# A change to a kernel

A Trainium2 kernel in Tile. Each change is traced through the code before it is run; then its result is given, and at the end why.

## The inputs

From the reference program:

~~~python
D_MODEL = 1024
BATCH = 1
SEQ = 2048
DEPTH = 2
CHUNK = 64
TM_HEAD = 64
TM_WIDTH = D_MODEL // 2
TM_HEADS = TM_WIDTH // TM_HEAD
TM_DECAY_RANK = 64
TM_AICL_RANK = 64
TM_LN_EPS = 64e-5
SC_WIDTH = D_MODEL // 2
SC_KERNEL = 3
CF_WIDTH = D_MODEL // 2
CF_KERNEL = 31
SSD_HEAD = 64
SSD_WIDTH = D_MODEL // 2
SSD_HEADS = SSD_WIDTH // SSD_HEAD
SSD_STATE = 128
SSD_GROUPS = 2
SSD_HPG = SSD_HEADS // SSD_GROUPS
SSD_CONV = 4
SSD_XBC = SSD_WIDTH + 2 * SSD_GROUPS * SSD_STATE
TM_COLS = 4 * TM_WIDTH + TM_DECAY_RANK + TM_AICL_RANK
SC_COLS = 4 * SC_WIDTH
EVEN_COLS = TM_COLS + SC_COLS
CF_COLS = 3 * CF_WIDTH
SSD_COLS = SSD_WIDTH + SSD_XBC + SSD_HEADS
ODD_COLS = CF_COLS + SSD_COLS
NORM_EPS = 1e-6
kernel_name = "hybrid_rwkv7_shortconv_conformer_ssd_trunk"
_first_inputs = setup_inputs
_narrow_inputs = setup_inputs
~~~

The reference program's inputs, by name, type and shape:

~~~text
x: float32 [1, 2048, 1024]
c: float32 [1, 1024]
ada_w: float32 [2, 1024, 3072]
ada_b: float32 [2, 3072]
norm_pre: float32 [2, 1024]
norm_post: float32 [2, 1024]
ev_w_in: float32 [1, 1024, 4224]
ev_w_out: float32 [1, 1024, 1024]
tm_mu: float32 [1, 2176]
tm_w0: float32 [1, 512]
tm_w2: float32 [1, 64, 512]
tm_a0: float32 [1, 512]
tm_a2: float32 [1, 64, 512]
tm_k_k: float32 [1, 8, 64]
tm_k_a: float32 [1, 8, 64]
tm_r_k: float32 [1, 8, 64]
tm_lnx_g: float32 [1, 512]
tm_lnx_b: float32 [1, 512]
sc_conv_w: float32 [1, 3, 512]
od_w_in: float32 [1, 1024, 3080]
od_w_out: float32 [1, 1024, 1024]
cf_conv_w: float32 [1, 31, 512]
cf_conv_b: float32 [1, 512]
cf_ln_g: float32 [1, 512]
cf_ln_b: float32 [1, 512]
ssd_conv_w: float32 [1, 4, 1024]
ssd_conv_b: float32 [1, 1024]
ssd_dt_bias: float32 [1, 8]
ssd_a_log: float32 [1, 8]
ssd_d: float32 [1, 8]
ssd_norm_g: float32 [1, 512]
~~~

## The kernel

This version passes the check below. Parts that the changes do not touch are left out, as marked.

~~~python
from contextlib import ExitStack
import numpy as np
import concourse.bass as bass
import concourse.tile as tile
from concourse import mybir
from concourse._compat import with_exitstack
F32 = mybir.dt.float32
F32R = mybir.dt.float32r
BF16 = mybir.dt.bfloat16
AF = mybir.ActivationFunctionType
ALU = mybir.AluOpType
AX = mybir.AxisListType
PSUM = bass.MemoryType.PSUM
DRAM = bass.MemoryType.DRAM
P = 128
D = 1024
KT = D // P
HALF = 1024
BL = 512
# ... lines 20 to 27 left out
_OFF = {}
# ... lines 29 to 34 left out
_COFF = {}
# ... lines 36 to 55 left out
class Job:
    def __init__(self, src, evac, pre=None, mm=None, keep=None, when=None):
        self.src, self.evac, self.pre, self.mm, self.keep, self.when = src, evac, pre, mm, keep, when
class Clock:
# ... lines 60 to 62 left out
    def spend(self, eng, op, args, kw):
        size = [int(np.prod(x.shape[1:])) for x in (*args, *kw.values()) if hasattr(x, "shape")]
        n = max(size, default=0)
        if eng == "P":
            per = 2 if op == "transpose" else 1 if kw["rhs"].dtype == F32R else 4
            n = P if op == "transpose" else int(np.prod(kw["rhs"].shape[1:]))
            self.now = self.chain = max(self.now, self.chain) + max(per * n, 64) / 2400
            return
        if eng == "D":
# ... lines 72 to 92 left out
class Core:
    def __init__(self, nc, clock):
        self.vector, self.scalar, self.gpsimd = (Metered(e, n, clock) for e, n in ((nc.vector, "V"), (nc.scalar, "A"), (nc.gpsimd, "G")))
        self.tensor, self.sync = Metered(nc.tensor, "P", clock), Metered(nc.sync, "D", clock)
class Feed:
    def __init__(self, trunk, order):
        self.trunk, self.jobs = trunk, [o[0] for o in order if not callable(o)]
        self.raw, self.w, self.made = [], {}, None
    def fetch(self):
        if self.jobs and len(self.raw) < 2 and (not self.jobs[0].when or self.jobs[0].when()):
            job = self.jobs.pop(0)
            self.raw.append((job, self.trunk.parts(job.src) if isinstance(job.src, list) else self.trunk.raw(job.src)))
    def prepare(self):
# ... lines 106 to 108 left out
        if self.raw and len(self.w) < 2:
            job, r = self.raw.pop(0)
            if isinstance(job.src, list):
                self.w[job] = r if job.mm else self.trunk.picked(r)
            else:
                w = self.trunk.split_w(r)
# ... lines 115 to 117 left out
class Trunk:
    def __init__(self, ctx, tc, I, out, T, dbg=None):
        self.clock, self.due, self.rings, self.inuse = Clock(), {}, {}, set()
        self.ctx, self.tc, self.nc, self.I, self.out, self.T = ctx, tc, Core(tc.nc, self.clock), I, out, T
        self.NH = T // HALF
        self.quick, self.ev, self.aux, self.bg, self.post, self.tail, self.urgent, self.slow = ([] for _ in range(8))
        self.held, self.waiting = False, 0
# ... lines 125 to 127 left out
        pool = lambda n, b, **k: ctx.enter_context(tc.tile_pool(name=n, bufs=b, **k))
        self.const = pool("const", 1)
        self.act = pool("act", 1)
        self.act_free = [self.act.tile([P, 2, KT * BL], F32R, name=f"act{n}") for n in range(2)]
        self.wp = pool("wp", 6)
        self.xp = pool("xp", 2)
        self.small = pool("small", 3)
        self.pp = pool("pp", 3, space=PSUM)
        self.tr = pool("tr", 2, space=PSUM)
# ... lines 137 to 139 left out
    def step(self, queue):
        held = False
        if queue:
            gen, c = queue[0], self.clock
            lag = self.lag[0 if queue is self.bg else 1 if queue is self.ev or queue is self.quick else 2 if queue is not self.slow else 3]
            if self.gated and (self.due.get(gen, 0) > c.now or c.lag("V") > (lag if queue is not self.slow else SLOWV) or c.lag("A") > 2 * lag or c.lag("G") > 4 * lag):
                return self.held
            c.chain = 0.0
            try:
                held = next(gen)
                self.due[gen] = c.chain and c.chain + self.slack[queue is self.bg]
            except StopIteration:
                self.due.pop(gen, None)
                queue.pop(0)
            c.chain = 0.0
        return held
    def evacuate(self, job, bl, ps, counts=True):
        rest = job.evac(bl, ps)
        if rest is not None:
            while next(rest, None) == "blocked":
                yield
            self.waiting -= counts
            yield
            yield from rest
        else:
            self.waiting -= counts
            yield
    def side(self):
        if self.urgent and not self.held:
            self.step(self.urgent)
        else:
            self.held = self.step(self.slow)
    def later(self, n, f):
        self.stores.append((self.ticks + n, f))
    def tick(self):
        self.ticks += 1
        while self.stores and self.stores[0][0] <= self.ticks:
            self.stores.pop(0)[1]()
        for queue in (self.bg, self.quick, self.ev, self.aux, self.post, self.tail):
            self.step(queue)
        self.side()
    def wait(self):
        self.clock.now += 0.2
        self.tick()
    def drain(self, *queues):
        while any(queues) or self.stores:
            self.wait()
    def ready(self, made, key):
        while key not in made:
# ... lines 189 to 198 stand in the diff
    def now(self, steps):
        while True:
            try:
                next(steps)
            except StopIteration as e:
                return e.value
            self.wait()
    def pause(self, n):
        for _ in range(1 if self.gated else n):
            yield
    def free(self, t):
        self.inuse.remove(id(t))
    def col(self, name, a=0, b=None):
        lo, hi = _OFF[name]
        return self.cp[:, lo + a:(hi if b is None else lo + b)]
    def cst(self, name):
        lo, hi = _COFF[name]
        return self.cc[:, lo:hi]
    def setup(self):
        nc, I = self.nc, self.I
        self.cp = self.const.tile([P, NCOL], F32, name="cp")
        nc.sync.dma_start(out=self.cp, in_=I["cols"])
        self.cc = self.const.tile([P, NCONST], F32, name="cc")
        nc.scalar.dma_start(out=self.cc, in_=I["consts"][:, :NCONST])
        self.ident = self.cst("ident")
        d = self.const.tile([P, 80], F32, name="derived")
        self.derived = d
        n = [0]
        def take(w):
            n[0] += w
            return d[:, n[0] - w:n[0]]
        V = nc.vector
        self.omu = take(17)
        V.tensor_scalar(out=self.omu, in0=self.col("mu"), scalar1=-1.0, scalar2=1.0, op0=ALU.mult, op1=ALU.add)
        self.hw0, self.ha0 = take(4), take(4)
        V.tensor_scalar(out=self.hw0, in0=self.col("w0"), scalar1=0.5, scalar2=None, op0=ALU.mult)
        V.tensor_scalar(out=self.ha0, in0=self.col("a0"), scalar1=0.5, scalar2=None, op0=ALU.mult)
        self.hka, self.omhka = take(4), take(4)
        V.tensor_scalar(out=self.hka, in0=self.col("k_a"), scalar1=0.5, scalar2=None, op0=ALU.mult)
        V.tensor_scalar(out=self.omhka, in0=self.col("k_a"), scalar1=-0.5, scalar2=1.0, op0=ALU.mult, op1=ALU.add)
        self.nkk = take(4)
        V.tensor_scalar(out=self.nkk, in0=self.col("k_k"), scalar1=-1.0, scalar2=None, op0=ALU.mult)
        self.lnxg8 = take(4)
        V.tensor_scalar(out=self.lnxg8, in0=self.col("lnx_g"), scalar1=8.0, scalar2=None, op0=ALU.mult)
        self.hsdb = take(8)
        V.tensor_scalar(out=self.hsdb, in0=self.col("sd_b"), scalar1=0.5, scalar2=None, op0=ALU.mult)
        self.hcfg, self.hcflb = take(4), take(4)
        V.tensor_scalar(out=self.hcfg, in0=self.col("cf_g"), scalar1=0.5, scalar2=None, op0=ALU.mult)
        V.tensor_scalar(out=self.hcflb, in0=self.col("cf_lb"), scalar1=0.5, scalar2=None, op0=ALU.mult)
        self.carry = self.const.tile([P, 17 + 8], F32, name="carry")
        V.memset(self.carry, 0.0)
        self.ones = self.const.tile([P, P], F32, name="ones")
        V.memset(self.ones, 1.0)
        self.nhalf = self.const.tile([P, 16], F32, name="nhalf")
        V.memset(self.nhalf, -0.5)
        self.gp = {}
        self.mod = [self.const.tile([P, 24], F32, name=f"mod{l}") for l in range(2)]
        self.gs = [self.const.tile([P, 16], F32, name=f"gs{l}") for l in range(2)]
        NBLK = self.T // BL
        self.y = [[self.dram.tile([4, 2, P, 2, BL], F32, name=f"y{l}_{b}") for b in range(NBLK)] for l in range(2)]
# ... lines 259 to 265 stand in the diff
        self.w1 = [[self.dram.tile([P, 2, BL], F32, name=f"w1_{j}_{z}") for z in range(2)] for j in range(24)]
        self.x1 = [self.dram.tile([P, D], F32, name=f"x1_{t}") for t in range(self.T // P)]
    def mod_tile(self, l, j, r):
        nc = self.nc
        m = self.mod[l][:, j:j + 1]
        nc.vector.scalar_tensor_tensor(out=r, in0=r, scalar=0.5, in1=self.cact, op0=ALU.mult, op1=ALU.mult, accum_out=m)
        nc.vector.tensor_tensor(out=m, in0=m, in1=self.col("ada_b", 24 * l + j, 24 * l + j + 1), op=ALU.add)
        if 8 <= j < 16:
            nc.vector.scalar_tensor_tensor(out=self.gs[l][:, j - 8:j - 7], in0=m, scalar=1.0,
                                           in1=self.col("norm_pre", 8 * l + j - 8, 8 * l + j - 7), op0=ALU.add, op1=ALU.mult)
        if j >= 16:
            nc.vector.tensor_tensor(out=self.gs[l][:, j - 8:j - 7], in0=m, in1=self.col("norm_post", 8 * l + j - 16, 8 * l + j - 15),
                                    op=ALU.mult)
    def modulation(self, l, tiles, spread):
        for j in tiles:
            r = self.raw(self.I["ada_w"][l, j], "h")
            for _ in range(spread):
                yield True
            self.mod_tile(l, j, r)
            yield
    def gate_row(self, l):
        nc = self.nc
        V = nc.vector
        gs = self.gs[l]
        dg = self.xp.tile([P, 8, P], F32, name="h")
        V.tensor_tensor(out=dg, in0=self.ident.unsqueeze(1).broadcast_to([P, 8, P]),
                        in1=gs[:, 8:16].unsqueeze(2).broadcast_to([P, 8, P]), op=ALU.mult)
        gp = self.const.tile([P, D], F32, name="gp")
        for hb in range(2):
            ps = yield from self.take("tr", [P, BL], 2)
            for q in range(4):
                nc.tensor.matmul(ps[:, q * P:(q + 1) * P], lhsT=self.ones, rhs=dg[:, hb * 4 + q], start=True, stop=True)
            V.tensor_copy(gp[:, hb * BL:(hb + 1) * BL], ps)
            self.free(ps)
            yield True
        self.gp[l] = gp
    def raw(self, src, tag="x", pool=None, bufs=2):
        r = (pool or self.xp).tile([P, D], F32, name=tag, bufs=bufs)
        self.nc.sync.dma_start(out=r if len(src.shape) == 2 else r.rearrange("p (k t) -> p k t", k=src.shape[1]), in_=src)
        return r
    def split(self, hi, lo, raw, eng=None):
        self.nc.scalar.copy(out=hi, in_=raw)
        (eng or self.nc.gpsimd).tensor_tensor(out=lo, in0=raw, in1=hi.bitcast(F32), op=ALU.subtract)
    def w_tile(self):
        return self.wp.tile([P, 2, BL], F32R, name="w")
    def split_w(self, r):
        w = []
        for z in range(2):
            t = self.w_tile()
            self.split(t[:, 0], t[:, 1], r[:, z * BL:(z + 1) * BL])
            w.append(t)
        return w
    def keep_parts(self, parts, w):
        for z in range(2):
            self.nc.sync.dma_start(out=parts[z], in_=w[z].bitcast(F32))
    def picked(self, w):
        return lambda i, k: w[k // 4][:, i, (k % 4) * P:(k % 4 + 1) * P]
    def parts(self, src):
        w = []
        for part in src:
            t = self.w_tile()
            self.nc.sync.dma_start(out=t.bitcast(F32), in_=part)
            w.append(t)
# ... lines 329 to 352 stand in the diff
            self.nc.tensor.matmul(ps, lhsT=w(i, k), rhs=a[:, j, k * BL:(k + 1) * BL],
                                  start=(k == 0 and i + j == 0), stop=(k == KT - 1 and i == 1))
            yield
    def proj(self, ps, w, a, key):
        n = 0
        for k in range(KT):
            while self.slices.get(key, KT) <= k:
                self.wait()
            for _ in self.proj_part(ps, w, a, k):
                n += 1
                if n % self.pace == 0:
                    self.tick()
    def run_jobs(self, order, feed):
        more = lambda n: any(not callable(o) and o[2] == order[n][2] for o in order[n + 1:])
        for n, o in enumerate(order):
            if callable(o):
                o()
                continue
            job, bl, key = o
            while job not in feed.w:
                feed.fetch()
                feed.prepare()
                if job not in feed.w:
                    self.wait()
            a = self.ready(self.h, key)
            if job.pre:
                job.pre(bl)
            while self.waiting > 2:
                self.wait()
            ps = self.pp.tile([P, BL], F32, name="pp")
            feed.prepare()
            feed.fetch()
            self.clock.chain = 0.0
            if job.mm:
                job.mm(ps, feed.w[job], a)
            else:
                self.proj(ps, feed.w[job], a, key)
            del feed.w[job]
            if not more(n):
                self.act_free.append(a)
            self.waiting += 1
            self.ev.append(self.evacuate(job, bl, ps))
            if len(self.ev) == 1:
                self.step(self.ev)
    def norm_rows(self, x):
        self.scale_rows(x, (yield from self.row_norm(x, self.nc.vector)))
    def row_norm(self, x, eng):
# ... lines 400 to 408 left out
        self.rstd(ss, D, 1e-6)
        return ss
    def scale_rows(self, x, ss):
        for part in x if isinstance(x, tuple) else (x,):
            self.nc.scalar.mul(out=part, in_=part, mul=ss)
    def to_columns(self, l, a, xs, d0, nd, off, eng=None):
        nc = self.nc
        n = len(xs) * P
        ps = yield from self.take("tr", [P, BL], 2, True)
        for dd in range(nd):
            for q, x in enumerate(xs):
                nc.tensor.transpose(out=ps[:, dd * n + q * P:dd * n + (q + 1) * P], in_=self.part(x, d0 + dd), identity=self.ident)
        for dd in range(nd):
            d = d0 + dd
            o = slice(d * BL + off, d * BL + off + n)
            src, hi, lo = ps[:, dd * n:(dd + 1) * n], a[:, 0, o], a[:, 1, o]
            gain, shift = self.gs[l][:, d:d + 1], self.mod[l][:, d:d + 1]
            if l == 0 and n < BL:
                nc.vector.tensor_scalar(out=src, in0=src, scalar1=gain, scalar2=shift, op0=ALU.mult, op1=ALU.add)
            else:
                nc.scalar.activation(out=src, in_=src, func=AF.Identity, scale=gain, bias=shift)
            nc.scalar.copy(out=hi, in_=src)
            nc.vector.tensor_tensor(out=lo, in0=src, in1=hi.bitcast(F32), op=ALU.subtract)
        self.free(ps)
    def x_rows(self, l, t, x):
        src = self.I["x"][t * P:(t + 1) * P] if l == 0 else self.x1[t]
        if isinstance(x, tuple):
            for z in range(2):
                self.nc.sync.dma_start(out=x[z], in_=src[:, z * BL:(z + 1) * BL])
        else:
            self.nc.sync.dma_start(out=x, in_=src)
        return x
    def part(self, x, d):
# ... lines 442 to 444 left out
    def hblock(self, l, b, spread=1):
        xs, normed, a = [], 0, None
        def load(done):
            z = len(xs)
            if z <= min(done, 1) and (l == 0 or all(b * 4 + z * 2 + q in self.x_done[0] for q in range(2))):
                xs.append([self.x_rows(l, b * 4 + z * 2 + q, self.xp.tile([P, D], F32, name="h")) for q in range(2)])
# ... lines 451 to 457 left out
        for z in range(2):
            while normed <= z:
# ... lines 460 to 465 left out
            if z == 0:
                while not self.act_free:
# ... lines 468 to 477 left out
    def first_block(self, begun):
        nc, t = self.nc, self.t
        halves = lambda *names: [t.tile([P, BL], F32, name=name, bufs=names.count(name)) for name in names]
        c = halves("X", "pr")
        for z in range(2):
            nc.sync.dma_start(out=c[z][0:1], in_=self.I["c"][:, z * BL:(z + 1) * BL])
        flat = lambda x: x.rearrange("p a b c -> p (a b c)" if len(x.shape) == 4 else "p a b -> p (a b)")
        rows = lambda x, n: [flat(x)[:, q * D:(q + 1) * D] for q in range(n)]
        ring = rows(self.SC, 4) + [t.tile([P, D], F32, name="BK", bufs=2) for _ in range(2)]
        xs = rows(self.UV, 2) + rows(self.BKT, 2)
        for q in range(4):
            self.x_rows(0, q, xs[q])
        raws, ws, kept, second = [], [], [], self.act_tile()
        room = [second[:, j // 4, j % 4 * D:(j % 4 + 1) * D].rearrange("p (i n) -> p i n", i=2) for j in range(8)]
        def load_mod(j):
            r = ring[j % 6]
            nc.sync.dma_start(out=r, in_=self.I["ada_w"][0, j // 2 + 8 * (1 - j % 2)])
            return r
        def load_ahead(j):
            if j < 2 * KT:
                r[j] = load_mod(j)
                if j % 2:
                    for n, job in enumerate(begun):
                        if j // 2 == WSTEP[n]:
                            raws.append((j // 2, job, self.raw(job.src)))
# ... lines 503 to 507 left out
            ps = self.pp.tile([P, BL], F32, name="pp")
            nc.tensor.matmul(ps, lhsT=self.ones[0:1], rhs=c[z][0:1], start=True, stop=True)
            crow.append(ps)
        self.cact = self.const.tile([P, D], F32, name="gp")
# ... lines 512 to 518 left out
        tiles = [self.pp.tile([P, BL], F32, name="pp") for _ in range(3)] + [self.ch.tile([P, BL], F32, name="ch")]
        tiles += [self.yps.tile([P, BL], F32, name="yp") for _ in range(2)]
        done = [0] * len(begun)
        def products(end, tick=False):
            for n, w in enumerate(ws):
# ... lines 524 to 528 left out
        for d in range(KT):
            while raws and raws[0][0] < d:
                n, (_, job, raw) = len(ws), raws.pop(0)
                w = [self.w_tile() if n < 3 else room[2 * (n - 3) + z] for z in range(2)]
                for z in range(2):
                    self.split(w[z][:, 0], w[z][:, 1], raw[:, z * BL:(z + 1) * BL], nc.vector if z else None)
                ws.append(self.picked(w))
                kept.append((job.keep, w))
            for j in range(2 * d, 2 * d + 2):
                self.mod_tile(0, j // 2 + 8 * (1 - j % 2), r.pop(j))
                load_ahead(j + 6)
            yield from self.to_columns(0, a, xs, d, 1, 0, nc.gpsimd)
            products(d)
        self.clock.now = max(self.clock.now, *self.clock.t.values())
        self.h[0, 0] = a
        for n, job in enumerate(begun):
            for k in range(done[n], KT):
                list(self.proj_part(tiles[n], ws[n], a, k))
                if n:
                    self.tick()
            if job.pre:
                job.pre(0)
            self.waiting += n < 3
            self.ev.append(self.evacuate(job, 0, tiles[n], n < 3))
        for parts, w in kept:
            self.keep_parts(parts, w)
        self.act_free.append(second)
    def rstd(self, ss, n, eps):
        nc = self.nc
        nc.gpsimd.tensor_scalar(out=ss, in0=ss, scalar1=1.0 / n, scalar2=eps, op0=ALU.mult, op1=ALU.add)
        nc.gpsimd.tensor_tensor(out=ss, in0=ss, in1=self.nhalf[:, 0:1], op=ALU.pow)
    def w_out(self, l, dh, key):
        while not self.act_free:
            yield True
        self.h[key], self.slices[key] = self.act_tile(), 0
        for k in range(KT):
            while id(self.wo[l][dh][k]) not in self.parted:
                self.held = self.step(self.slow)
                yield True
            self.nc.sync.dma_start(out=self.h[key].bitcast(F32)[:, :, k * BL:(k + 1) * BL], in_=self.wo[l][dh][k])
            self.slices[key] = k + 1
            for _ in range(WOPACE):
                yield True
    def out_jobs(self, l, ts, dh, key):
        def evac(t, ps):
            A, V, G = self.nc.scalar, self.nc.vector, self.nc.gpsimd
            first = t not in self.begun
# ... lines 576 to 582 stand in the diff
                sq = yield from self.take("tA", [P, BL], 1, "blocked")
            o = yield from self.take("yo", [P, BL], 2, "blocked")
            if first:
                sq = o
            else:
                self.nc.sync.dma_start(out=o, in_=self.od[t])
            A.activation(out=sq, in_=ps, func=AF.Square, accum_out=self.begun[t][:, dh:dh + 1])
            if first:
                A.copy(out=o, in_=ps)
                def store():
                    self.nc.sync.dma_start(out=self.od[t], in_=o)
                    self.free(o)
                    self.kept.add(t)
                self.later(STORE, store)
                return
            self.free(sq)
            ss2, gp = self.begun.pop(t), self.ready(self.gp, l)
            ss = self.small.tile([P, 1], F32, name="ss")
            V.tensor_tensor(out=ss, in0=ss2[:, 0:1], in1=ss2[:, 1:2], op=ALU.add)
            self.rstd(ss, D, 1e-6)
            yield "blocked"
            own = slice(dh * BL, (dh + 1) * BL)
            V.scalar_tensor_tensor(out=ps, in0=ps, scalar=ss, in1=gp[:, own], op0=ALU.mult, op1=ALU.mult)
            V.tensor_tensor(out=x[:, own], in0=x[:, own], in1=ps, op=ALU.add)
            yield
            own = slice((1 - dh) * BL, (2 - dh) * BL)
            V.scalar_tensor_tensor(out=o, in0=o, scalar=ss, in1=gp[:, own], op0=ALU.mult, op1=ALU.mult)
            G.tensor_tensor(out=x[:, own], in0=x[:, own], in1=o, op=ALU.add)
            self.free(o)
# ... lines 612 to 617 stand in the diff
        return [(Job([self.y[l][t // 4][t % 4, z] for z in range(2)], evac, when=ready(t)), t, key) for t in ts]
    def y_store(self, l, b, j, o):
        hi = yield from self.take("yh", [P, BL], 1 if l == 0 else 2, dtype=F32R)
        lo = o.bitcast(F32R)
        self.nc.scalar.copy(out=hi, in_=o)
        self.nc.vector.tensor_tensor(out=lo, in0=o, in1=hi.bitcast(F32), op=ALU.subtract)
        def store():
            for i, part in enumerate((hi, lo)):
                self.nc.sync.dma_start(out=self.y[l][b][:, j // 4, :, i, j % 4 * P:(j % 4 + 1) * P].rearrange("q p n -> p q n"),
                                       in_=part.bitcast(F32).rearrange("p (q n) -> p q n", q=4))
            self.free(o)
            self.free(hi)
            self.ystores[l][b] += 1
        self.later(STORE, store)
    def even_setup(self):
        nc = self.nc
        p = self.st
        self.SC = p.tile([P, 16, 2, P], F32, name="SC")
        self.AR = p.tile([P, 16, P], F32, name="AR")
        self.BKT = p.tile([P, 16, 2, CH], F32, name="BKT")
        self.UV = p.tile([P, 16, 2, CH], F32, name="UV")
        self.scal = p.tile([P, 16, 2], F32, name="scal")
        self.PL = p.tile([P, 16], F32, name="PL")
        self.reset = p.tile([P, BL], BF16, name="reset")
        nc.vector.memset(self.reset, 1.0)
        nc.vector.memset(self.reset[:, 0:BL:CH], 0.0)
        self.steps, self.y_live, self.decays = 0, 0, 0
        self.lora = p.tile([P, 2, BL], F32R, name="lora")
        self.w2 = [[] for _ in range(4)]
        self.S = [None] * 4
        for g in range(4):
            s = p.tile([P, CH], F32, name=f"S{g}", bufs=2)
            nc.vector.memset(s, 0.0)
            self.S[g] = s
    def mixed(self, ps, ti, tag):
        nc = self.nc
        q = self.t.tile([P, BL + 1], F32, name="q")
        nc.scalar.activation(out=q[:, 1:BL + 1], in_=ps, func=AF.Copy, scale=self.col("mu", ti, ti + 1))
        nc.gpsimd.tensor_copy(q[:, 0:1], self.carry[:, ti:ti + 1])
        nc.gpsimd.tensor_copy(self.carry[:, ti:ti + 1], q[:, BL:BL + 1])
        o = yield from self.take(tag, [P, BL], 2, "blocked")
        nc.vector.scalar_tensor_tensor(out=o, in0=ps, scalar=self.omu[:, ti:ti + 1], in1=q[:, 0:BL], op0=ALU.mult, op1=ALU.add)
        return o
    def even(self, b):
        A = self.nc.scalar
        V = self.nc.vector
        lo, hi = slice(0, 64), slice(64, 128)
        def J(ti, evac, pre=None):
            return Job(self.w0[ti], evac, pre) if b else Job(self.I["w_in0"][ti], evac, pre, keep=self.w0[ti])
        def evac_wda(bl, ps):
            while self.decays:
                yield "blocked"
            self.decays = 4
            o = yield from self.mixed(ps, 16, "tG")
            A.activation(out=o[lo], in_=o[lo], func=AF.Tanh)
            yield
            w, a = self.lora[:, 0], self.lora[:, 1]
            A.copy(out=w[lo], in_=o[lo])
            A.copy(out=a[hi], in_=o[hi])
            V.tensor_tensor(out=w[hi], in0=o[lo], in1=w.bitcast(F32)[lo], op=ALU.subtract)
            V.tensor_tensor(out=a[lo], in0=o[hi], in1=a.bitcast(F32)[hi], op=ALU.subtract)
# ... lines 679 to 691 left out
    def rwkv_jobs(self, blk, u, J, written):
# ... lines 693 to 695 left out
        mult, add = ALU.mult, ALU.add
# ... lines 697 to 704 left out
        def decay(bl):
            p, pc = place(bl)
            w2 = self.w2[p]
            if not w2:
                raw = t.tile([P, P], F32, name="w2a2")
                nc.sync.dma_start(out=raw, in_=self.I["w2a2"][:, p * P:(p + 1) * P])
                yield
                w2[:] = [self.st.tile([P, P], F32R, name=f"{n}{p}") for n in ("wh", "ah", "wal")]
                for r in range(2):
                    for half in R:
                        A.copy(out=w2[r][half], in_=raw[R[r]])
                    V.tensor_tensor(out=w2[2][R[r]], in0=raw[R[r]], in1=w2[r].bitcast(F32)[R[r]], op=ALU.subtract)
                yield
            while not written or bl and BK[0] is None:
                yield
            lw = yield from self.take("tA", [P, BL])
            ps = yield from self.take("tr", [P, BL], 2)
# ... lines 722 to 728 left out
            pt = t.tile([P, 8, CH + 1], F32, name="tP", bufs=2)
# ... lines 730 to 735 left out
            ps = yield from self.take("tr", [P, BL], 2)
            TE.matmul(ps, lhsT=w2[1], rhs=self.lora[:, 1], start=True, stop=False)
            TE.matmul(ps, lhsT=w2[2][R[1]], rhs=self.lora[R[1], 1], start=False, stop=True)
            th = t.tile([P, BL], F32, name="tD", bufs=2)
# ... lines 740 to 748 left out
        def evac_k(bl, ps):
            p, pc = place(bl)
            while E[bl] is None:
                yield "blocked"
            km = yield from self.mixed(ps, 4 + p, "tG")
            kap = kp[bl] = yield from self.take("sc", [P, BL], 2, "blocked")
            A.mul(out=kap, in_=km, mul=self.nkk[:, pc])
            sq = yield from self.take("tA", [P, BL], 1, "blocked")
# ... lines 757 to 760 left out
            bk = BK[bl] = t.tile([P, 8, P], F32, name="BK", bufs=2)
# ... lines 762 to 767 left out
        def norm(bl, sq):
            yield
            ps = yield from self.take("tr", [P, 4, 2], 2)
# ... lines 771 to 774 left out
            ss = self.small.tile([P, 4, 2], F32, name="kss", bufs=2)
# ... lines 776 to 785 left out
        def scores(bl, rm):
            p, pc = place(bl)
            for c4 in range(2):
                c0 = bl * 8 + c4 * 4
                while self.steps < unit - 4 + c4 * 4:
# ... lines 791 to 799 left out
                while normed[bl] is None:
# ... lines 801 to 806 left out
                while any(id(ps) in self.inuse for ps in self.rings[0, "tr"][-2:]):
                    yield
                pss = []
                for r in range(2):
                    ps = yield from self.take("tr", [P, 4, P], 2)
# ... lines 812 to 825 left out
            for r in range(2):
                ps = yield from self.take("tr", [P, 8, CH], 2)
# ... lines 828 to 838 left out
        def value(bl, vm):
            ps = yield from self.take("tr", [P, BL], 2)
            TE.matmul(ps, lhsT=self.cst("onesbd"), rhs=kf[bl], start=True, stop=True)
            yield
            o = bv[bl] = t.tile([P, BL], F32, name="bv", bufs=2)
            V.tensor_tensor(out=o, in0=ps, in1=vm, op=mult)
            self.free(ps)
            ps = yield from self.take("tr", [P, 4, 2, CH], 2)
# ... lines 847 to 856 left out
        def evac_g(bl, ps):
            gm = yield from self.mixed(ps, 12 + 2 * u + bl, "tG")
            th = yield from self.take("tA", [P, BL], 1, "blocked")
            A.activation(out=th, in_=gm, func=AF.Tanh, scale=0.5)
            yield
            o = sg[bl] = t.tile([P, BL], F32, name="sg", bufs=2)
# ... lines 863 to 870 left out
    def wkv(self, b, u, bv, sg, valued, turned):
        while len(valued) < 2 or len(turned) < 2:
            yield
        while self.y_live:
# ... lines 875 to 882 left out
    def inverse(self):
# ... lines 884 to 886 left out
        X = t.tile([P, 16, 32], F32, name="X")
        nc.sync.dma_start(out=X.rearrange("p j t -> p (j t)"), in_=self.I["consts"][:, NCONST:NCONST + 512])
        mult, add = ALU.mult, ALU.add
        TT = t.tile([P, 32, 32], F32, name="BK", bufs=2)
        quad = [(1 - q // 2, q % 2, slice(q * 32, q * 32 + 32)) for q in range(4)]
        for hd, blk, rows in quad:
            src = SC[rows, :, hd, blk * 32:blk * 32 + 32].rearrange("p c t -> p t c").unsqueeze(2).broadcast_to([32, 32, 2, 16])
            V.transpose(out=TT[rows], in_=src)
# ... lines 895 to 908 left out
        ps = yield from self.take("tr", [P, 16, 32], 2)
        XF = t.tile([P, 32, 16, 2], F32, name="BK", bufs=2)
        V.tensor_tensor(out=XF, in0=X.rearrange("p j t -> p t j").unsqueeze(3).broadcast_to([P, 32, 16, 2]),
                        in1=self.cst("parity").unsqueeze(1).unsqueeze(1).broadcast_to([P, 32, 16, 2]), op=mult)
        XT = t.tile([P, 32, 2, 16], F32, name="BK", bufs=2)
# ... lines 914 to 926 left out
        ps = yield from self.take("tr", [P, 16, 32], 2)
# ... lines 928 to 934 left out
    def wkv_step(self, u, c, yp):
        nc = self.nc
        V, G, TE = nc.vector, nc.gpsimd, nc.tensor
        SC, AR, UV, BKT = self.SC, self.AR, self.UV, self.BKT
# ... lines 939 to 943 left out
        sp = [self.small.tile([P, CH], F32, name=f"sp{bl}", bufs=2) for bl in range(2)]
# ... lines 945 to 955 left out
        z = self.small.tile([P, 2, CH], F32, name="z", bufs=2)
# ... lines 957 to 969 left out
        for bl in range(2):
            p = 2 * u + bl
            sn = self.st.tile([P, CH], F32, name=f"S{p}", bufs=2)
# ... lines 973 to 977 left out
    def wkv_out(self, b, u, yp, bv, sg):
        nc = self.nc
        V, A, G, TE = nc.vector, nc.scalar, nc.gpsimd, nc.tensor
        add, mult = ALU.add, ALU.mult
# ... lines 982 to 1005 left out
        for z in range(2):
# ... lines 1007 to 1009 left out
            ps = yield from self.take("tr", [P, 4, P], 2)
# ... lines 1011 to 1019 left out
        for bl in range(2):
            V.tensor_tensor(out=o[bl], in0=o[bl], in1=bv[bl], op=add)
            yield
            while sg[bl] is None:
# ... lines 1024 to 1027 left out
    def shortconv_jobs(self, b, g, J):
        nc = self.nc
        V, A, G = nc.vector, nc.scalar, nc.gpsimd
        add, mult = ALU.add, ALU.mult
# ... lines 1032 to 1035 left out
        def evac_h(bl, ps):
            hs[bl] = yield from self.take("tG", [P, BL], 2, "blocked")
            A.copy(out=hs[bl], in_=ps)
        def evac_c(bl, ps):
# ... lines 1040 to 1044 left out
            acc = us[bl] = yield from self.take("sc", [P, BL], 2, "blocked")
# ... lines 1046 to 1051 left out
        def evac_g(bl, ps):
            th = yield from self.take("tA", [P, BL], 1, "blocked")
# ... lines 1054 to 1061 left out
    def odd_setup(self):
# ... lines 1063 to 1077 left out
        s = p.tile([P, BL], F32, name="S", bufs=2)
        V.memset(s, 0.0)
        self.S = s
    def odd(self, b):
        W = lambda ti: self.w1[ti]
        st = {"B": [None] * 2, "C": [None] * 2, "sz": [None] * 4, "co": [None] * 4, "cg": [None] * 4}
        jobs = [Job([self.wdt], lambda bl, ps: self.evac_dt(b, st, ps), mm=self.mm_dt, when=lambda: id(self.wdt) in self.parted)]
# ... lines 1085 to 1088 left out
        def last(bl, ps, f=jobs[-1].evac):
# ... lines 1090 to 1100 left out
        def last(bl, ps, f=cf[-1].evac):
# ... lines 1102 to 1104 left out
        for job in jobs[1:] + cf:
            job.when = lambda job=job: all(id(part) in self.parted for part in job.src)
        return [(job, 0, (1, b)) for job in jobs + cf]
    def evac_gate(self, out, j, ps, tag):
        out[j] = th = yield from self.take(tag, [P, BL], 4, "blocked")
        self.nc.scalar.activation(out=th, in_=ps, func=AF.Tanh, scale=0.5)
        self.nc.vector.scalar_tensor_tensor(out=th, in0=th, scalar=1.0, in1=ps, op0=ALU.add, op1=ALU.mult)
    def evac_glu(self, st, g, ps):
        st["th"] = yield from self.take("tA", [P, BL], 1, "blocked")
        self.nc.scalar.activation(out=st["th"], in_=ps, func=AF.Tanh, scale=0.5)
    def evac_val(self, st, g, ps):
        nc = self.nc
        V, A = nc.vector, nc.scalar
        u = yield from self.take("u", [P, BL + 30], 2, "blocked")
# ... lines 1119 to 1123 left out
    def conv31(self, st, g, u):
        nc = self.nc
        V, A, G = nc.vector, nc.scalar, nc.gpsimd
        add, mult = ALU.add, ALU.mult
        w = lambda j: self.cfw[:, 4 * j + g:4 * j + g + 1]
        acc = st["co"][g] = self.t.tile([P, BL], F32, name="co", bufs=4)
# ... lines 1130 to 1136 left out
    def conf_out(self, b, st):
        nc = self.nc
        V, A, G, TE = nc.vector, nc.scalar, nc.gpsimd, nc.tensor
        add, mult = ALU.add, ALU.mult
# ... lines 1141 to 1144 left out
        for q in range(4):
            ps = yield from self.take("tr", [P, BL], 2)
# ... lines 1147 to 1156 left out
            x = t.tile([P, BL], F32, name="xn", bufs=4)
# ... lines 1158 to 1161 left out
        for g in range(4):
            ps = yield from self.take("tr", [P, BL], 2)
# ... lines 1164 to 1168 left out
            th = t.tile([P, BL], F32, name="pr", bufs=2)
# ... lines 1170 to 1177 left out
    def evac_xbc(self, j, st, ps):
        nc = self.nc
        V, A, G = nc.vector, nc.scalar, nc.gpsimd
        add, mult = ALU.add, ALU.mult
        t = self.t
        u = t.tile([P, BL + 3], F32, name="u4", bufs=2)
# ... lines 1184 to 1186 left out
        acc = t.tile([P, BL], F32, name="sx" if j < 4 else "sB" if j < 6 else "sC", bufs=2)
# ... lines 1188 to 1192 left out
        th = t.tile([P, BL], F32, name="th", bufs=2)
# ... lines 1194 to 1203 left out
    def xs_t(self, st, j, x):
        yield from self.pause(5)
        ps = yield from self.take("tr", [P, 4, P], 2)
# ... lines 1207 to 1214 left out
    def split_dt(self, r):
# ... lines 1216 to 1221 left out
        nc.sync.dma_start(out=self.wdt, in_=w.bitcast(F32))
# ... lines 1223 to 1229 left out
    def evac_dt(self, b, st, ps):
        raw = yield from self.take("tA", [16, BL], 1, "blocked")
        self.nc.scalar.copy(out=raw, in_=ps[0:16])
        self.aux.append(self.ssd_dt(b, st, raw))
    def ssd_dt(self, b, st, raw):
        nc = self.nc
        V, A, G, TE = nc.vector, nc.scalar, nc.gpsimd, nc.tensor
        add, mult = ALU.add, ALU.mult
        t = self.t
        yield from self.pause(8)
        ps = yield from self.take("tr", [P, 4, 16], 2)
        for q in range(4):
            TE.transpose(out=ps[:, q], in_=raw[:, q * P:(q + 1) * P], identity=self.ident[0:16, 0:16])
        self.free(raw)
# ... lines 1244 to 1247 left out
        mk = lambda n, bufs=1: t.tile([P, 4, 8], F32, name=n, bufs=bufs)
# ... lines 1249 to 1267 left out
        ps = yield from self.take("tr", [P, 4, 8], 2)
        TE.matmul(ps, lhsT=self.cst("tri"), rhs=da, start=True, stop=True)
# ... lines 1270 to 1273 left out
        ps = yield from self.take("tr", [32, P], 2)
# ... lines 1275 to 1284 left out
    def ssd_chunk(self, b, q, st):
        nc = self.nc
        V, A, G, TE = nc.vector, nc.scalar, nc.gpsimd, nc.tensor
        add, mult, sub = ALU.add, ALU.mult, ALU.subtract
        t = self.t
        while "ad" not in st or not st.get("xT_done") or st["C"][1] is None:
# ... lines 1291 to 1296 left out
        rep = t.tile([P, 8, P], F32, name="rep", bufs=2)
        nc.sync.dma_start(out=rep, in_=ad[q * 8:(q + 1) * 8].unsqueeze(0).broadcast_to([P, 8, P]))
        ps = yield from self.take("tr", [P, 4, P], 2)
# ... lines 1300 to 1337 left out
        sn = self.st.tile([P, BL], F32, name="S", bufs=2)
# ... lines 1339 to 1347 left out
        while st["sz"][3] is None:
            yield
        ps = yield from self.take("tr", [P, BL], 2)
# ... lines 1351 to 1357 left out
                self.free(z)
        sq = t.tile([P, BL], F32, name="th", bufs=2)
        ss = self.small.tile([P, 1], F32, name="ss")
        A.activation(out=sq, in_=y, func=AF.Square, accum_out=ss)
        self.rstd(ss, SSDW, 4e-6)
        yield from self.pause(4)
        A.mul(out=y, in_=y, mul=ss)
        yield from self.pause(4)
        ps = yield from self.take("tr", [P, 4, P], 2)
        for j in range(4):
            TE.transpose(out=ps[:, j], in_=y[:, j * P:(j + 1) * P], identity=self.ident)
        yield
        o = yield from self.take("yo", [P, 4, P], 2)
        V.tensor_tensor(out=o, in0=ps, in1=self.col("sd_ng").unsqueeze(2).broadcast_to([P, 4, P]), op=mult)
        self.free(ps)
        hi = yield from self.take("yh", [P, BL], 2, dtype=F32R)
        flat = o.rearrange("p j n -> p (j n)")
        A.copy(out=hi, in_=flat)
        V.tensor_tensor(out=flat.bitcast(F32R), in0=flat, in1=hi.bitcast(F32), op=sub)
        def store():
            for i, part in enumerate((hi.bitcast(F32), flat)):
                nc.sync.dma_start(out=self.y[1][b][q, 1, :, i], in_=part)
            self.free(o)
            self.free(hi)
            self.ystores[1][b] += 1
        self.later(STORE, store)
        yield
LAG = 3.0, 2.0, 2.0, 2.0
PACE = 2, 4
SLACK = (0.2, 0.4),
EARLY = 7
AHEAD0 = 8
BEGUN = 6
WSTEP = 0, 0, 1, 2, 3, 4
SSDW = 512
WOPACE, STORE, SLOWV = 3, 8, 8.0
def tile_trunk(ctx, tc, I, out, T):
    k = Trunk(ctx, tc, I, out, T)
    k.setup()
    NB = T // BL
    with ExitStack() as e:
        k.st = e.enter_context(tc.tile_pool(name="st0", bufs=1))
        k.t = e.enter_context(tc.tile_pool(name="t0", bufs=1))
        k.even_setup()
# ... lines 1402 to 1408 stand in the diff
            return (lambda: k.urgent.append(k.w_out(l, dh, key))), k.out_jobs(l, ts, dh, key)
        ahead = lambda l, b, spread=1: [lambda: k.urgent.append(k.hblock(l, b, spread))]
        def put(block, at, what):
            n = [i for i, o in enumerate(block) if not callable(o) and o[2][0] != "wo"][at - 1] + 1 if at else 0
            while n < len(block) and (callable(block[n]) or block[n][2][0] == "wo"):
# ... lines 1414 to 1421 stand in the diff
        at = 1, 4, 5, 7, 8, 10, 11, 13, 14, 14, 19, 21, 23, 25
        for p, o in zip(at, [load[0], *jobs[0], load[1], *jobs[1][:4]]):
            put(blocks[-1], p, [o])
        put(blocks[-1], 32, ahead(1, 0, 2))
        blocks[-1] += jobs[1][4:]
        order = sum(blocks, [])
        blocks = [k.odd(b) for b in range(NB)]
        tiles = lambda b: range(4 * b, 4 * b + 4)
        at = 1, 3, 5, 7, 9, 9, 12, 13, 15, 16
        for b, (l, ts) in enumerate([(0, tiles(2)), (0, tiles(3)), (1, tiles(0)), (1, tiles(1))]):
            last = b == NB - 1
            load, jobs = zip(*[outs(l, ts if not dh or not last else range(4, 4 * NB), dh) for dh in range(2)])
            for p, o in zip(at, [load[0], *jobs[0], load[1], *jobs[1][:4]]):
                put(blocks[b], p, [o])
            if not last:
                put(blocks[b], at[-1], ahead(1, b + 1, 2))
            if b == 1:
                put(blocks[1], 23, [lambda: k.slow.append(k.gate_row(1))])
        again, first = outs(1, range(8, 4 * NB), 0)
        blocks[-1] += [again, *jobs[1][4:8], *first[:4]] + [j for two in zip(jobs[1][8:], first[4:]) for j in two]
        order1 = sum(blocks, [])
        feed = Feed(k, order + order1)
        k.run_jobs(order, feed)
        k.drain(k.ev, k.quick, k.aux, k.urgent, k.bg, k.post, k.tail)
    with ExitStack() as e:
        k.st = e.enter_context(tc.tile_pool(name="st1", bufs=1))
        k.t = e.enter_context(tc.tile_pool(name="t1", bufs=1))
        k.odd_setup()
        k.gated, k.pace = False, PACE[1]
        k.run_jobs(order1, feed)
        k.drain(k.ev, k.quick, k.aux, k.bg, k.post, k.tail)
    return k
def lay_out(inputs):
    a = {n: np.asarray(v) for n, v in inputs.items()}
    f = {}
    f["x"] = np.ascontiguousarray(a["x"][0])
    tiles = lambda w: np.ascontiguousarray(w.reshape(KT, P, w.shape[1] // P, P).transpose(2, 1, 0, 3)).reshape(-1, P, D)
    f["ada_w"] = np.ascontiguousarray(a["ada_w"].transpose(0, 2, 1)).reshape(2, 24, P, D)
    f["c"] = a["c"]
    f["w_in0"] = tiles(a["ev_w_in"][0])
    w = a["od_w_in"][0]
    pad = np.zeros((D, 112), np.float32)
    w = np.concatenate([w, w[:, -8:], pad], 1)
    f["w_in1"] = tiles(w)
# ... lines 1466 to 1470 left out
    parts = {
# ... lines 1472 to 1478 left out
    f["cols"] = np.concatenate([parts[n] for n, _ in _COLS], 1)
    f["consts"] = host_constants()
    return {n: np.ascontiguousarray(v, dtype=np.float32) if v.dtype == np.float32 else v for n, v in f.items()}
def kernel(**inputs):
    import concourse.bacc as bacc
    from concourse.bass_utils import run_bass_kernel_spmd
    T = inputs["x"].shape[1]
    nc = bacc.Bacc("TRN2", target_bir_lowering=False, num_devices=1, dynamic_dma_scratch_size=256)
    arrays, I = {}, {}
    for n, v in lay_out(inputs).items():
        arrays[f"in_{n}_dram"] = v
        I[n] = nc.dram_tensor(f"in_{n}_dram", v.shape, mybir.dt.from_np(v.dtype), kind="ExternalInput").ap()
    out = nc.dram_tensor("out_0_dram", (T, D), F32, kind="ExternalOutput").ap()
    with tile.TileContext(nc) as tc, ExitStack() as ctx:
        tile_trunk(ctx, tc, I, out, T)
    r = run_bass_kernel_spmd(nc, [arrays], core_ids=[0])
    return r.results[0]["out_0_dram"].reshape(1, T, D)
~~~

## The check

Each version is built for the chip and then run in the instruction-level simulator with its race detector on. The run must end, and the outputs must be finite and agree with the reference within bounds. A version can fail by a data race, a semaphore race, a deadlock, NaN or inf, wrong values, a read of memory that it has not written, or a refusal by the build. The simulator fills memory that was never written with NaN and refuses most reads of bytes that still belong to an earlier tile. Tile gives a tile its slot at its first write; tiles of one tag take their slots in the order in which the code first writes them, while other ready work may be reordered; a deadlock over slots is found when the kernel is built.

## Change 1, to the kernel above

~~~diff
--- before.py
+++ after.py
@@ -189,10 +189,10 @@
             self.wait()
         return made[key]
     def take(self, name, shape, bufs=1, busy=None, dtype=F32):
-        ring = self.rings.setdefault((id(self.t) if name != "tr" else 0, name), [])
+        ring = self.rings.setdefault((id(self.t) if name not in ("tr", "x") else 0, name), [])
         while len(ring) >= bufs and id(ring[-bufs]) in self.inuse:
             yield busy
-        t = self.tr.tile(shape, F32, name=name) if name == "tr" else self.t.tile(shape, dtype, name=name, bufs=bufs)
+        t = {"tr": self.tr, "x": self.xp}[name].tile(shape, F32, name=name) if name in ("tr", "x") else self.t.tile(shape, dtype, name=name, bufs=bufs)
         ring.append(t)
         self.inuse.add(id(t))
         return t
@@ -259,7 +259,7 @@
         self.wo = [[[self.dram.tile([P, 2, BL], F32, name=f"wo{l}_{dh}_{k}") for k in range(KT)] for dh in range(2)] for l in range(2)]
         self.od = [self.dram.tile([P, BL], F32, name=f"od{t}") for t in range(self.T // P)]
         self.oss = self.const.tile([P, 16, 2], F32, name="oss")
-        self.kept, self.parted = set(), set()
+        self.kept, self.parted, self.stored, self.begun_split = set(), set(), 0, 0
         self.begun, self.x_done, self.ystores = {}, [set(), set()], [[0] * NBLK for _ in range(2)]
         self.w0 = [[self.dram.tile([P, 2, BL], F32, name=f"w0_{j}_{z}") for z in range(2)] for j in range(33)]
         self.wdt = self.dram.tile([P, 2, BL], F32, name="wdt")
@@ -329,24 +329,32 @@
         return w
     def presplit(self, tiles):
         for src, parts in tiles:
-            lo = self.raw(src)
+            lo = yield from self.take("x", [P, D], 2)
+            self.nc.sync.dma_start(out=lo if len(src.shape) == 2 else lo.rearrange("p (k t) -> p k t", k=src.shape[1]), in_=src)
             if parts is self.wdt:
                 yield True
                 self.split_dt(lo)
+                self.free(lo)
                 self.parted.add(id(parts))
                 yield
                 continue
-            hi = self.xp.tile([P, D], F32, name="x")
+            hi = yield from self.take("x", [P, D], 2)
             yield True
-            yield
             for z in range(2):
                 own = slice(z * BL, (z + 1) * BL)
                 self.split(hi[:, own].bitcast(F32R), lo[:, own].bitcast(F32R), lo[:, own])
-                yield
-            for z in range(2):
-                for i, part in enumerate((hi, lo)):
-                    self.nc.sync.dma_start(out=parts[z][:, i], in_=part[:, z * BL:(z + 1) * BL])
-                self.parted.add(id(parts[z]))
+            def store(parts=parts, hi=hi, lo=lo):
+                for z in range(2):
+                    for i, part in enumerate((hi, lo)):
+                        self.nc.sync.dma_start(out=parts[z][:, i], in_=part[:, z * BL:(z + 1) * BL])
+                    self.parted.add(id(parts[z]))
+                self.stored += 1
+                self.free(hi)
+                self.free(lo)
+            self.later(STORE, store)
+            self.begun_split += 1
+            yield
+            while self.stored < self.begun_split:
                 yield
     def proj_part(self, ps, w, a, k):
         for i, j in ((0, 0), (0, 1), (1, 0)):
@@ -576,7 +584,7 @@
             if first:
                 self.begun[t] = self.oss[:, t % 16]
             else:
-                x = self.x_rows(l, t, self.xp.tile([P, D], F32, name="x"))
+                x = self.x_rows(l, t, (yield from self.take("x", [P, D], 2, "blocked")))
                 while t not in self.kept:
                     yield "blocked"
                 self.kept.remove(t)
@@ -612,6 +620,7 @@
             def store():
                 self.nc.sync.dma_start(out=self.x1[t] if l == 0 else self.out[t * P:(t + 1) * P], in_=x)
                 self.x_done[l].add(t)
+                self.free(x)
             self.later(STORE, store)
             yield
         ready = lambda t: lambda: self.ystores[l][t // 4] == KT
@@ -1402,7 +1411,6 @@
         blocks = [k.even(b) for b in range(NB)]
         list(k.first_block([o[0] for o in blocks[0][:BEGUN]]))
         blocks[0] = blocks[0][BEGUN:]
-        k.slow += [k.modulation(0, range(16, 24), 1), k.modulation(1, range(24), 1), k.gate_row(0)]
         keys = iter(range(4 * NB))
         def outs(l, ts, dh):
             key = "wo", next(keys)
@@ -1414,8 +1422,9 @@
                 n += 1
             block[n:n] = what
         split_wo = lambda l: [(I["w_out"][l, dh][:, k2 * D:(k2 + 1) * D], k.wo[l][dh][2 * k2:2 * k2 + 2]) for dh in range(2) for k2 in range(KT // 2)]
-        split_w = [(I["w_in1"][j], k.w1[j]) for j in range(24)] + [(I["w_in1"][24], k.wdt)]
-        put(blocks[1], 0, [lambda: k.slow.append(k.presplit(split_wo(0) + split_w + split_wo(1)))])
+        split_w = [(I["w_in1"][24], k.wdt)] + [(I["w_in1"][j], k.w1[j]) for j in (*range(16, 24), *range(12, 16), *range(12))]
+        put(blocks[1], 0, [lambda: k.slow.extend(
+            [k.presplit(split_wo(0)), k.modulation(0, range(16, 24), 1), k.gate_row(0), k.presplit(split_w), k.modulation(1, range(24), 1), k.presplit(split_wo(1))])])
         for b in range(NB - 1):
             put(blocks[b], AHEAD0, ahead(0, b + 1))
         load, jobs = zip(*[outs(0, range(8), dh) for dh in range(2)])
~~~

### Trace

1. Hunks in diff order.
 - `take`: a "x" ring keyed 0, tiles from `self.xp` (tag "x", 2 slots).
 - `setup`: counters `stored` and `begun_split`, both 0.
 - `presplit`: lo and hi now come from `take("x")`. Both halves are split in one step, the four DMAs go into a deferred `store`, and there is a wait on `stored`.
 - `out_jobs`: x comes from `take("x", ..., "blocked")` and is freed in its store.
 - `tile_trunk`: the initial `k.slow += [...]` (both modulations and `gate_row(0)`) is removed.
 - `split_w` is reordered. Slow work is now queued at block 1 as split_wo(0), modulation 0 (tiles 16 to 23), `gate_row(0)`, split_w, modulation 1 (24 tiles), split_wo(1). Tags touched by the move: "h" in xp, "gp" in const, "tr" in PSUM.

2. `take`: does anything else write tag "x" outside the ring? `raw(src)` does, through `Feed.fetch`, for sources that are not lists. `J` in `even` gives `self.w0[ti]` (a list) when b is nonzero, and the out and odd jobs use lists. Raw "x" tiles therefore belong to block 0 and the first block only. The presplit lambda sits at the head of block 1, after every block 0 job has been taken from `feed.w`. The expression `{...}[name]` is evaluated only for the two names, and the tiles are [P, D] F32. No conflict here.

3. `presplit`, first trip: lo is taken and its DMA written, hi is taken, and `yield True` sets held so the next side step is slow again. `split` writes hi, then lo in place, for z = 0 and 1. `store` is deferred 8 ticks with its arguments bound as defaults, so late binding is not a fault. `begun_split` becomes 1, and the loop polls until `stored` is 1. The middle and last trips are alike, since the generators run one after another from `queue[0]`. The wdt item bypasses both counters and frees lo itself. The DMA is issued after the splits in code order, and the DRAM parts are tiles whose dependencies are tracked. The data path holds.

4. Can the two-slot ring lock itself? Suppose an evac holds X, so the ring is [.., X]. presplit takes lo, giving [X, lo], and hi waits while X is in use. When X's store runs, `tick` steps `ev` before `side`. If an evac is then at its take, it appends X2 and the ring is [X, lo, X2]. hi now tests `ring[-2]`, which is lo, held by the very generator that is waiting. Nothing frees lo, and every later take also tests lo. That is an endless Python wait. It needs presplit at its hi take while a second dh = 1 evac is waiting. Out jobs with dh = 1 start late in block 3, and slow is not in the final drain list, so the meeting is possible but depends on timing.

5. The `out_jobs` hunk alone: x is written by `x_rows` as soon as it is taken, and is freed after the store DMA is issued. The reuse then waits on that DMA through the tile's release. Apart from step 4 this is sound.

6. The moved slow list: which waits go with the removed line? Formerly the order was modulation 0, modulation 1, `gate_row(0)`. Now `gate_row(0)` precedes modulation 1. What do they share? `first_block` has `self.cact = self.const.tile([P, D], F32, name="gp")`, and `gate_row` has `gp = self.const.tile([P, D], F32, name="gp")`. The pool is `pool("const", 1)`: one slot for tag "gp". `mod_tile` reads `in1=self.cact` for every tile of both layers.

7. Follow that slot. cact holds it until its last reader, now `mod_tile(1, 23)`. The first write of gp for layer 0 is `V.tensor_copy(gp[:, ...], ps)` in `gate_row(0)`, emitted before all 24 layer 1 readers. The copy waits for cact's release, and the release waits for 24 instructions that come later in the code. Before the change every cact reader stood ahead of that copy; now 24 stand behind it.

8. Could the scheduler bring those 24 forward, since other ready work may be reordered? Each needs an "h" slot from `self.raw(self.I["ada_w"][l, j], "h")`. Tag "h" has two slots, first written in code order. In `gate_row(0)` two "tr" tiles are filled by matmuls, and both wait for the blocked copies into gp. dg can be released after those matmuls, but both "tr" slots stay occupied, so every later "tr" tile waits.

9. Is there an "h" user between the gate and the last layer 1 modulation? `hblock` allocates "h" tiles for x rows, and they are released only after `to_columns`, which transposes into a "tr" tile. If one hblock falls between, the cycle is: gp copy, cact release, `mod_tile(1, ..)`, "h" slot, hblock's transposes, "tr" slot, gp copy.

10. Count the gap. 25 split_w items each cost the 8-tick store plus about three steps, so roughly 275 ticks. Modulation 1 adds about 48 steps. split_wo(0) and the rest before the gate take about 110 or more. A block is about 33 jobs of 24 matmuls at pace 2, near 400 ticks. The gate falls in block 1 and modulation 1 ends near or past tick 430. The V, A and G lag gate in `step`, along with urgent work, stretches this further. `ahead(0, 3)` enters at job 8 of block 2, near tick 500, and `ahead(0, 2)` at job 8 of block 1, near tick 100. An hblock inside the stretched interval is likely though not proved, because the `Clock` lines are left out.

11. Even with no hblock between, the build would have to run all 24 modulations while both "tr" slots and the "gp" slot stand blocked. Nothing printed forbids that, so a narrow escape remains.

12. Is layer 1 modulation ready in time for `hblock(1, 0)`, which reads `gs[1]` and `mod[1]`? Python has no printed wait for it. With slow work delayed a late finish would read unwritten columns, but the hblock lines are partly left out. This ranks below, since the slot cycle is met at the build.

13. Weighing: the single "gp" slot with cact read after `gate_row(0)` ranks first, because the inverted order is on every schedule and the cycle closes through "h" and "tr". The ring lock of step 4 ends the same way. The forecast is a deadlock found when the kernel is built, with a reordering escape as the main doubt.

Verdict before the run: it deadlocks (chance of passing: 10 in 100).

### Result

The version deadlocked.

~~~text
DeadlockException: Deadlock detected!
Tile X_7226 (needed by I-7227, InstDMACopy from kernel.py::91) is waiting for a slot of tag 'X' (without tag= or offset=, a tile's tag is its name) of pool 't0' (bufs=1); all of that tag's slots are held by X_5742.
Tile gp_5363 (needed by I-5369, InstTensorCopy from kernel.py::91) is waiting for a slot of tag 'gp' (without tag= or offset=, a tile's tag is its name) of pool 'const' (bufs=1); all of that tag's slots are held by gp_351.
Tile h_7565 (needed by I-7566, InstDMACopy from kernel.py::91) is waiting for a slot of tag 'h' (without tag= or offset=, a tile's tag is its name) of pool 'xp' (bufs=2); all of that tag's slots are held by h_7259, h_7261.
Tile tP_7828 (needed by I-7829, InstMemset from kernel.py::91) is waiting for a slot of tag 'tP' (without tag= or offset=, a tile's tag is its name) of pool 't0' (bufs=2); all of that tag's slots are held by tP_6414, tP_6674.
Tile tr_5528 (needed by I-5530, InstMatmult from kernel.py::91) is waiting for a slot of tag 'tr' (without tag= or offset=, a tile's tag is its name) of pool 'tr' (bufs=2); all of that tag's slots are held by tr_5364, tr_5385.
Tile q_5860 (needed by I-5862, InstTensorCopy from kernel.py::91) is waiting for a slot of tag 'q' (without tag= or offset=, a tile's tag is its name) of pool 't0' (bufs=1); all of that tag's slots are held by q_5706.
Tile tG_5793 (needed by I-5794, InstTensorScalarPtr from kernel.py::91) is waiting for a slot of tag 'tG' (without tag= or offset=, a tile's tag is its name) of pool 't0' (bufs=2); all of that tag's slots are held by tG_5515, tG_5661.
Tile pp_5797 (needed by I-5802, InstMatmult from kernel.py::91) is waiting for a slot of tag 'pp' (without tag= or offset=, a tile's tag is its name) of pool 'pp' (bufs=3); all of that tag's slots are held by pp_5442, pp_5544, pp_5663.
[cut]
~~~

## Trying a fix

Steps 6 to 8 found it: gp_5363, written by I-5369 in `gate_row(0)`, waits for gp_351, which is `cact`; tr_5528 waits behind that gate's tr_5364 and tr_5385. Layer 1 modulation must precede the gate. Step 4's ring lock is mended too. The message is cut.

~~~diff
--- before.py
+++ after.py
@@ -330,4 +330,6 @@
     def presplit(self, tiles):
         for src, parts in tiles:
+            while any(id(x) in self.inuse for x in self.rings.get((0, "x"), [])[-2:]):
+                yield
             lo = yield from self.take("x", [P, D], 2)
             self.nc.sync.dma_start(out=lo if len(src.shape) == 2 else lo.rearrange("p (k t) -> p k t", k=src.shape[1]), in_=src)
@@ -1425,5 +1427,5 @@
         split_w = [(I["w_in1"][24], k.wdt)] + [(I["w_in1"][j], k.w1[j]) for j in (*range(16, 24), *range(12, 16), *range(12))]
         put(blocks[1], 0, [lambda: k.slow.extend(
-            [k.presplit(split_wo(0)), k.modulation(0, range(16, 24), 1), k.gate_row(0), k.presplit(split_w), k.modulation(1, range(24), 1), k.presplit(split_wo(1))])])
+            [k.presplit(split_wo(0)), k.modulation(0, range(16, 24), 1), k.modulation(1, range(24), 1), k.gate_row(0), k.presplit(split_w), k.presplit(split_wo(1))])])
         for b in range(NB - 1):
             put(blocks[b], AHEAD0, ahead(0, b + 1))
~~~

All readers of `cact` now precede the first write of gp, so its release no longer waits for later work. Waiting for both x slots lets `presplit` take lo and hi together. The gate comes about 48 slow steps later; it must still finish before the first dh = 1 evacuation, and its h and tr tiles could meet those of an `hblock`. No space is added. Passing is more likely than not. Chance of passing: 66 in 100.

The patched version passed the check.

The build and the check pass (the patched version was not run on a chip), so the patch cures the slot cycle. It gives up the early gate and the load of lo while the other "x" slot is busy. The wait for both slots is not proven, as no run tested it alone. Another place to mend is `ready`: called inside `evac` before the gate has finished, its `self.wait()` would step the generator that is still running.

## Why change 1 failed

The check states the deciding rule: tiles of one tag are first written in code order. In a one-slot tag, the next tile's first write therefore needs the release of the tile in the slot, which comes after its last reader. The kernel above was protected by queuing both modulations before `k.gate_row(0)`.

In change 1 the 24 layer 1 readers of `cact` come after the first write of gp in the code, and each needs an "h" slot. The held "h" pair is likely the row pair of an `hblock`, whose `to_columns` needs "tr", and the gate's two "tr" tiles wait for the copies into gp. The waits in pool `t0` are likely consequences.

On a chip. The build stops while the instructions are being ordered, so no program exists and nothing reaches a chip.

The trace in hindsight. The forecast was right, and steps 6 and 7 decided it, with steps 8 and 9 tracing the path through "tr" and "h". Two counts in step 10 are false. It charges all 25 `split_w` items the 8-tick store, but the wdt item leaves by `continue` without that wait, as step 3 says. It also adds about three steps to each store, where the printed lines add one: the take is one tick, the split is the next, and the store runs eight ticks after the split, in the tick in which the next item is taken.

Recounted without the lag gate and urgent work, 24 items at nine ticks make 216, with two steps more for wdt, so about 218 and not 275. The work before the gate shrinks in the same way, to about 90 ticks, and modulation 1 would end near tick 360. The order of gp and its readers is the same, so the forecast does not change. The estimate in step 10 rested on left-out `Clock` lines. The result settles step 11's escape: the build did not get through, and the held "h" pair fits an intervening `hblock`.

The ring lock of step 4 did not cause this result, since the Python code ran on to the slot check. Step 13 is false where it says that the lock ends the same way: by step 4 it is an endless wait in Python, which never reaches that check. The patched version closes it by waiting for both "x" slots, but no run showed that it would have been met. Step 12's missing wait for `gs[1]` and `mod[1]` is not settled: the patched version queues that modulation earlier but prints no wait, and the doubt rests partly on left-out `hblock` lines.

To carry over. When a change reorders queued generators that allocate from a one-slot tag, list every reader of the tile now in that slot and check that all of them are still emitted before the next tile's first write, including where two variables share one tile name, as `self.cact` and `gp` do.
